# A change to a kernel

A Trainium2 kernel in raw Bass. Each change is traced through the code before it is run; then its result is given, and at the end why.

## The inputs

From the reference program:

~~~python
D_MODEL = 1024
BATCH = 1
SEQ = 256
DEPTH = 2
GRID_W = 64
CTX_LEN = 256
N_MIXERS = 4
QBLOCK = 128
ROPE_BASE = 10000.0
LN_EPS = 1e-5
RMS_EPS = 1e-6
NEG_INF = -1e30
DEEPNORM_ALPHA = (2.0 * DEPTH) ** 0.25
DEEPNORM_BETA = (8.0 * DEPTH) ** -0.25
MLA_HEADS = 16
MLA_NOPE_DIM = 64
MLA_ROPE_DIM = 32
MLA_V_DIM = 64
MLA_Q_LORA = 384
MLA_KV_LORA = 256
NA_HEADS = 16
NA_HEAD_DIM = 64
NA_ROWS = 8
NA_COLS = 16
NA_QCOLS = 16
NA_KCOLS = 32
DIFF_HEADS = 8
DIFF_HEAD_DIM = 64
SWA_HEADS = 16
SWA_KV_HEADS = 4
SWA_HEAD_DIM = 64
SWA_WINDOW = 128
FFN_HIDDEN = 2816
FFN_CONV = 3
DEPTH_2 = 1
NSA_HEADS = 8
NSA_KV_GROUPS = 2
NSA_HEAD_DIM = 64
NSA_HEADS_PER_GROUP = NSA_HEADS // NSA_KV_GROUPS
NSA_WIDTH = NSA_HEADS * NSA_HEAD_DIM
NSA_KV_WIDTH = NSA_KV_GROUPS * NSA_HEAD_DIM
CMP_LEN = 32
CMP_STRIDE = 16
SLC_LEN = 64
SLC_TOPN = 16
WINDOW = 512
Q_BLOCK = 128
ROPE_THETA = 500000.0
ROPE_DIM = NSA_HEAD_DIM // 4
HG_HEADS = 4
HG_KEY_DIM = 128
HG_VAL_DIM = 128
HG_CHUNK = 64
def setup_inputs(seed=0):
    out = dict(first_inputs(seed))
    for name, value in second_inputs(seed + 1).items():
        if name != "x":
            out[name + "_2"] = value
    return out
def setup_inputs(seed=0):
    import zlib
    import numpy as np
    out = dict(_drawn_inputs(seed))
    spreads = {}
    factors = {'ada_b': 3.008,
     'ffn_conv_b': 8.0,
     'mla_q_norm': 8.0,
     'mla_kv_norm': 8.0,
     'na_rpb': 8.0,
     'attn_norm_2': 3.861,
     'hg_norm_2': 4.019,
     'ffn_norm_2': 2.801,
     'b_grp_2': 7.201,
     'b_rtr_2': 4.775,
     'final_norm_2': 26.945,
     'cmp_pos_2': 8.0}
    for name, (base, spread) in spreads.items():
        noise = np.random.default_rng([zlib.crc32(name.encode()), seed]).standard_normal(out[name].shape)
        drawn = base * np.exp(spread * noise) if base else spread * noise
        out[name] = jnp.asarray(drawn.astype(out[name].dtype))
    for name, factor in factors.items():
        out[name] = (out[name] * factor).astype(out[name].dtype)
    return out
~~~

## The kernel

This version passes the check below. Parts that the changes do not touch are left out, as marked.

~~~python
import math
from contextlib import ExitStack
import numpy as np
import concourse.bass as bass
from concourse import mybir
F32 = mybir.dt.float32
ACT = mybir.ActivationFunctionType
ALU = mybir.AluOpType
AX = mybir.AxisListType
P = 128
D = 1024
KT = D // P
CTX = 256
LAT = 256
T = CTX + LAT
DEPTH = 2
ALPHA = (2.0 * DEPTH) ** 0.25
# ... lines 18 to 20 left out
GRID_W = 64
MLA_H, DN, DR, DV = 16, 64, 32, 64
QK = DN + DR
QL, KVL = 384, 256
QLT, KVT = QL // P, KVL // P
# ... lines 26 to 28 left out
NSA_PAIRS = 4
NCMP = 15
HG = 4
EXPERTS, GROUPS, PER_GROUP = 32, 4, 8
# ... lines 33 to 38 stand in the diff
        ("ln1_g", DEPTH * KT), ("ln1_b", DEPTH * KT), ("ln2_g", DEPTH * KT), ("ln2_b", DEPTH * KT),
        ("conv_w", DEPTH * 3 * 2 * FT), ("conv_b", DEPTH * 2 * FT),
        ("q_norm", QLT), ("kv_norm", KVT), ("attn_norm", KT), ("ffn_norm", KT),
        ("hg_lb", 2 * HG), ("hg_norm", 1), ("cmp_pos", 32),
        ("w_gate24", KT * 24), ("w_route", KT * 36), ("b_route", 36), ("final_norm", D)]
VOFF, _at = {}, 0
for _n, _w in VECS:
    VOFF[_n] = (_at, _w)
    _at += _w
NVEC = _at
LEVELS = [64, 32, 16, 8, 4, 2, 1]
# ... lines 50 to 56 stand in the diff
    _at += _w
NCONST = _at
# ... lines 59 to 65 stand in the diff
          ("proj", 7, 6144), ("cmp", 2, 4096), ("branch", 2, 4096), ("w_out", 2, 4096),
          ("moe", 2 * EXPERTS, 6144)]
FIRST, _at = {}, 0
for _n, _c, _w in STREAM:
    FIRST[_n] = _at
    _at += _c
CHUNKS = {n: c for n, c, _ in STREAM}
def each(k):
# ... lines 74 to 80 stand in the diff
    "proj": ("proj_tile_done", each(6)), "cmp": ("cmp_used", each(1)),
    "branch": ("branch_done", lambda c: KT), "w_out": ("w_out_y_ready", each(4)),
    "moe": (None, None),
}
class Kernel:
# ... lines 86 to 91 stand in the diff
        self.norm_counts = {w: (0, 0, 0) for w in self.norms}
        self.flips = {"pe": 0, "dve": 0}
        self.outs = {"pe": 0, "dve": 0}
    def sem(self, name):
        if name not in self.sems:
            self.sems[name] = self.ctx.enter_context(self.nc.semaphore(name))
        return self.sems[name]
    def vec(self, name, i=0, n=None):
        off, w = VOFF[name]
        return self.V[:, off + i:off + (w if n is None else i + n)]
    def con(self, name, i=0, n=None):
        off, w = COFF[name]
        return self.C[:, off + i:off + (w if n is None else i + n)]
    def phase_end(self, eng, who):
        self.phases[who] += 1
        eng.drain().then_inc(self.phase_done, 1)
        eng.wait_ge(self.phase_done, 3 * self.phases[who])
    def link(self, eng, who, ins):
        self.links[who] += 1
        s = self.chain[who]
        ins.then_inc(s, 1)
        eng.wait_ge(s, self.links[who])
    def chunks(self, pe, name, body, count=None, start=0):
        g0 = FIRST[name] + start
        n = (CHUNKS[name] if count is None else count)
        turns = n // 2
        if turns >= 2:
            with pe.Fori(0, turns) as it:
                for s in range(2):
                    g = g0 + s
                    pe.wait_ge(self.w_loaded[g % 2], it * 16 + 16 * (g // 2 + 1))
                    body(it * 2 + s + start, self.ring[g % 2])
            done = 2 * turns
        else:
            done = 0
        for j in range(done, n):
            g = g0 + j
            pe.wait_ge(self.w_loaded[g % 2], 16 * (g // 2 + 1))
            body(j + start, self.ring[g % 2])
    def counted(self, eng, n, body):
# ... lines 132 to 134 left out
        if n % 2:
            body(n - 1)
    def build(self):
        nc = self.nc
        with ExitStack() as ctx:
# ... lines 140 to 142 left out
            self.ring = [sb(f"ring{i}", [P, SLOT]) for i in range(RING)]
            self.H = sb("residual", [P, KT, T])
            self.A = sb("layer_input", [P, KT, T])
            arena = sb("arena", [P, FT * T + 32 * LAT + KT * T])
            self.arena = arena[:, :]
            self.B = arena[:, 0:FT * T]
            self.N = arena[:, FT * T:FT * T + 32 * LAT]
            self.X = arena[:, FT * T + 32 * LAT:]
# ... lines 151 to 153 left out
            self.ADA = sb("ada", [P, DEPTH, 48, 2])
            self.S = sb("stats", [P, 256])
            self.R = sb("rstd", [P, T])
            self.bank = [ctx.enter_context(nc.psum_tensor(f"bank{i}", [P, 512], F32)) for i in range(8)]
            self.w_loaded = [self.sem(f"w_loaded{i}") for i in range(RING)]
            self.phase_done = self.sem("phase_done")
            self.chain = {"dve": self.sem("dve_link"), "act": self.sem("act_link")}
            self.const_in, self.bias_in = self.sem("const_in"), self.sem("bias_in")
# ... lines 162 to 180 stand in the diff
                self.sync_program(sp)
    def stages(self):
        return [self.ada, self.modulate_first, self.mla_in, self.mla_heads, self.mla_out,
                lambda w, e: self.ffn(w, e, 0), self.na_heads, self.na_out,
                lambda w, e: self.ffn(w, e, 1),
                self.proj, self.compress, self.nsa_heads, self.hgrn, self.branches,
# ... lines 187 to 195 stand in the diff
                sp.dma_start(self.ring[s][:, 0:width], w[j]).then_inc(self.w_loaded[s], 16)
            first = 0
            if g0 == 0:
                for j in range(RING):
                    load(j, j, j)
                first = RING
            while first < min(n, RING):
                g = g0 + first - RING
                before = max((m for m in FIRST if FIRST[m] <= g), key=FIRST.get)
                sem, upto = CHUNK_USED[before]
                sp.wait_ge(self.sem(sem), upto(g - FIRST[before]))
                load(first, (g0 + first) % 2, g0 + first)
# ... lines 208 to 210 left out
            if turns >= 2:
                with sp.Fori(0, turns) as it:
                    for s in range(2):
                        g = g0 + first + s
                        if name == "moe":
                            sem = ("moe_a_used", "moe_down_done")[s]
                            sp.wait_ge(self.sem(sem), it + 1)
                        else:
                            sp.wait_ge(self.sem(sem), upto(it * 2 + (first + s - RING)))
                        load(it * 2 + first + s, g % 2, g)
                first += 2 * turns
# ... lines 222 to 227 stand in the diff
            self.late("sp", sp)
        sp.wait_ge(self.sem("result_ready"), 1)
        sp.dma_start(self.out.rearrange("a (t p) d -> p (a t) d", p=P),
                     self.result()).then_inc(self.sem("result_out"), 16)
        sp.wait_ge(self.sem("result_out"), 16)
    def mm(self, pe, out, lhs, rhs):
        for k, (a, b) in enumerate(zip(lhs, rhs)):
            last = pe.matmul(out, a, b, start=(k == 0), stop=(k == len(lhs) - 1))
        return last
    def norm(self, who, eng, c0, write, src=None, tiles=KT, centre=True, dim=D, eps=LN_EPS, sq=None):
        w = T - c0
        src = src or (lambda k: self.H[:, k, c0:T])
        xc = self.X[:, :].rearrange("p (k t) -> p k t", k=KT)
        sq = sq or (lambda k: self.A[:, k, c0:T])
# ... lines 242 to 249 left out
        if who == "pe":
            if centre:
                self.mm(eng, mu, [self.con("mean")] * tiles, [src(k) for k in range(tiles)])\
# ... lines 253 to 293 left out
    def project_residual(self, who, eng, name, rhs, nk, per_chunk, gate, layer, segs):
# ... lines 295 to 298 left out
        if who == "pe":
            def body(j, slot):
                for s in range(per_chunk):
                    oc = j * per_chunk + s
                    first_two = isinstance(oc, int) and oc < 2
                    if not first_two:
                        eng.wait_ge(y_used, oc - 1)
                    o = s % 2
                    m = self.mm(eng, self.bank[o][:, 0:w],
                                [slot[:, (s * nk + k) * P:(s * nk + k + 1) * P] for k in range(nk)],
                                [rhs(k) for k in range(nk)])
                    m.then_inc(y_ready, 1)
            for j in range(CHUNKS[name]):
                g = FIRST[name] + j
                eng.wait_ge(self.w_loaded[g % 2], 16 * (g // 2 + 1))
                body(j, self.ring[g % 2])
        if who == "dve":
            tmp = self.X[:, 0:w]
            for oc in range(tiles):
# ... lines 318 to 323 left out
                for seg in segs:
                    part = slice(CTX * seg - c0, CTX * seg - c0 + 256)
                    last = eng.tensor_scalar(tmp[:, part], y[:, part],
                                             self.ADA[:, layer, gate * KT + oc, seg:seg + 1], None, ALU.mult)
                self.link(eng, who, last)
                last = eng.scalar_tensor_tensor(out=self.H[:, oc, c0:T], in0=self.H[:, oc, c0:T],
# ... lines 330 to 333 left out
    def flip(self, who, eng, src, dst, tiles, rows, name):
        n0 = self.flips.get(who, 0)
        self.flips[who] = n0 + tiles
        turned, copied = self.sem("turned"), self.sem("turned_copied")
        if who == "pe":
            for k in range(tiles):
                if n0 + k >= 2:
                    eng.wait_ge(copied, n0 + k - 1)
                for t in range(rows):
                    last = eng.transpose(self.bank[(n0 + k) % 2][:, t * P:(t + 1) * P], src(t, k),
                                         self.con("ident"))
                last.then_inc(turned, 1)
        if who == "dve":
            for k in range(tiles):
# ... lines 348 to 378 stand in the diff
        b = self.B
        v = {}
        at = 0
        for name, n in (("cq", QLT * T), ("ckv", KVT * T), ("kpe", T), ("kpr", LAT),
                        ("q0", T), ("q1", T), ("qr0", LAT), ("qr1", LAT), ("qt0", LAT), ("qt1", LAT),
                        ("kt0", T), ("kt1", T), ("v0", 4 * DV), ("v1", 4 * DV)):
# ... lines 385 to 387 left out
        v["p"] = self.X[:, 0:1536]
        v["pt"] = self.X[:, 1536:3072]
        v["o"] = self.A[:, :, :].rearrange("p k t -> p (k t)").rearrange("p (t d) -> p t d", t=4)
        return v
    def mla_in(self, who, eng):
        v = self.mla_views()
        cq = v["cq"].rearrange("p (k t) -> p k t", k=QLT)
        ckv = v["ckv"].rearrange("p (k t) -> p k t", k=KVT)
        if who == "pe":
            g = FIRST["mla_in"]
            eng.wait_ge(self.w_loaded[g % 2], 16 * (g // 2 + 1))
            slot = self.ring[g % 2]
            for m in range(6):
                wd = P if m < 5 else QK
                last = self.mm(eng, self.bank[m][0:wd, :],
                               [slot[:, m * D + k * wd:m * D + (k + 1) * wd] for k in range(KT)],
                               [self.A[:, k, :] for k in range(KT)])
# ... lines 405 to 414 left out
        def scaled(dst, gain):
            def write(k, x, r):
                self.link(eng, who, eng.tensor_tensor(x, x, r, ALU.mult))
                self.link(eng, who, eng.tensor_scalar(dst[:, k, :], x, self.vec(gain, k, 1), None, ALU.mult))
            return write
        sq = lambda k: self.A[:, k, :]
        self.norm(who, eng, 0, scaled(cq, "q_norm"), src=lambda k: cq[:, k, :], tiles=QLT, centre=False,
                  dim=QL, eps=RMS_EPS, sq=sq)
        self.norm(who, eng, 0, scaled(ckv, "kv_norm"), src=lambda k: ckv[:, k, :], tiles=KVT, centre=False,
                  dim=KVL, eps=RMS_EPS, sq=sq)
        if who == "pe":
            eng.matmul(self.bank[2][0:QK, 0:LAT], self.con("rot_mla")[0:QK, :], v["kpe"][0:QK, CTX:T],
                       start=True, stop=True)
        self.phase_end(eng, who)
        if who == "dve":
            r = slice(DN, QK)
            self.link(eng, who, eng.tensor_tensor(v["kpr"][r, :], self.bank[2][r, 0:LAT],
                                                  self.con("sin_mla")[r, :], ALU.mult))
            self.link(eng, who, eng.tensor_tensor(v["kt0"][r, CTX:T], v["kpe"][r, CTX:T],
                                                  self.con("cos_mla")[r, :], ALU.mult))
# ... lines 435 to 440 left out
    def mla_heads(self, who, eng):
        v = self.mla_views()
        names = ("proj_done", "q_copied", "kv_copied", "rot_done", "rotated", "scored", "max_ready",
# ... lines 444 to 449 stand in the diff
        p, pt = v["p"], v["pt"].rearrange("p (b q) -> p b q", q=P)
        ptiles = [p[:, 0:256], p[:, 256:512], p[:, 512:1024], p[:, 1024:1536]]
        mx, nb, rs, rc = [[self.S[:, 64 + 16 * e + 4 * n:64 + 16 * e + 4 * n + 4] for e in range(2)]
                          for n in range(4)]
        bank = self.bank
        g0 = FIRST["mla_head"]
        def pe_project(h, e):
            slot = self.ring[(g0 + e) % 2]
            eng.wait_ge(self.w_loaded[(g0 + e) % 2], (h - e) * 8 + 16 * ((g0 + e) // 2 + 1))
            if isinstance(h, int) and h == 0:
# ... lines 460 to 463 left out
            self.mm(eng, bank[0][0:QK, :], [slot[:, k * QK:(k + 1) * QK] for k in range(QLT)],
                    [cq[:, k, :] for k in range(QLT)])
            o = QLT * QK
            self.mm(eng, bank[1][0:DN, :], [slot[:, o + k * DN:o + (k + 1) * DN] for k in range(KVT)],
                    [ckv[:, k, :] for k in range(KVT)])
            o += KVT * DN
            for t in range(4):
                last = self.mm(eng, bank[2][:, t * DV:(t + 1) * DV],
# ... lines 472 to 477 stand in the diff
            eng.matmul(bank[2][0:QK, 256:512], self.con("rot_mla")[0:QK, :], v[f"q{e}"][0:QK, CTX:T],
                       start=True, stop=True).then_inc(s["rot_done"], 1)
            eng.wait_ge(s["o_used"], h + 1)
            q, qr, k = v[f"q{e}"], v[f"qr{e}"], v[f"kt{e}"]
            for t in range(2):
                last = eng.matmul(bank[3][:, t * 256:(t + 1) * 256], q[0:QK, t * P:(t + 1) * P],
# ... lines 484 to 489 stand in the diff
                eng.matmul(bank[4 + t][:, CTX:T], qr[0:QK, t * P:(t + 1) * P], k[0:QK, CTX:T],
                           start=True, stop=True).then_inc(s["scored"], 1)
        def pe_tail(h, e):
            for n, (b, tile0, blocks) in enumerate(((6, 0, 4), (7, 2, 4), (3, 3, 4))):
                eng.wait_ge(s["exp_done"], 4 * h + (2, 3, 4)[n])
                for j in range(blocks):
                    src = ptiles[j // 2][:, (j % 2) * P:(j % 2 + 1) * P] if n == 0 \
# ... lines 497 to 502 stand in the diff
            for t in range(4):
                bl = ((0, 1), (2, 3), (4, 5, 6, 7), (8, 9, 10, 11))[t]
# ... lines 505 to 510 stand in the diff
            eng.wait_ge(s["q_copied"], h + 1)
            eng.tensor_tensor(v[f"qt{e}"][0:QK, :], v[f"q{e}"][0:QK, CTX:T], self.con("cos_mla")[0:QK, :],
                              ALU.mult).then_inc(link, 1)
        def dve_max(h, e):
            eng.wait_ge(s["rot_done"], h + 1)
            eng.tensor_tensor(v[f"qr{e}"][0:QK, :], bank[2][0:QK, 256:512], self.con("sin_mla")[0:QK, :],
                              ALU.mult).then_inc(link, 1)
            eng.wait_ge(link, self.mla_links(h, 0))
            eng.tensor_tensor(v[f"qr{e}"][0:QK, :], v[f"qr{e}"][0:QK, :], v[f"qt{e}"][0:QK, :],
                              ALU.add).then_inc(s["rotated"], 1)
            eng.wait_ge(s["scored"], 3 * h + 1)
            eng.tensor_reduce(mx[e][:, 0:2], bank[3][:, :].rearrange("p (t k) -> p t k", t=2), AX.X, ALU.max)
            for t in range(2):
                eng.wait_ge(s["scored"], 3 * h + 2 + t)
                last = eng.tensor_reduce(mx[e][:, 2 + t:3 + t], bank[4 + t][:, :], AX.X, ALU.max)
            last.then_inc(link, 1)
            eng.wait_ge(link, self.mla_links(h, 1))
            eng.tensor_scalar(nb[e], mx[e], -scale, None, ALU.mult).then_inc(s["max_ready"], 1)
        def dve_tail(h, e):
            eng.wait_ge(s["exp_done"], 4 * h + 4)
            eng.reciprocal(rc[e], rs[e]).then_inc(link, 1)
            eng.wait_ge(s["turned"], 3 * h + 2)
            eng.tensor_copy(v["pt"][:, 512:1024], bank[7][:, :]).then_inc(s["pt_dve"], 1)
            eng.wait_ge(s["o_done"], h + 1)
            eng.wait_ge(link, self.mla_links(h, 2))
# ... lines 536 to 541 stand in the diff
            eng.copy(v[f"v{e}"], bank[2][:, 0:256]).then_inc(s["kv_copied"], 1)
        def act_exp(h, e):
            eng.wait_ge(s["max_ready"], h + 1)
            src = [bank[3][:, 0:256], bank[3][:, 256:512], bank[4][:, :], bank[5][:, :]]
            for t in range(4):
                eng.activation(ptiles[t], src[t], ACT.Exp, bias=nb[e][:, t:t + 1], scale=scale,
# ... lines 548 to 550 left out
            eng.copy(v["pt"][:, 0:512], bank[6][:, :]).then_inc(s["pt_act"], 1)
            eng.wait_ge(s["turned"], 3 * h + 3)
            eng.copy(v["pt"][:, 1024:1536], bank[3][:, :]).then_inc(s["pt_act"], 1)
        steps = {"pe": (pe_project, pe_scores, pe_tail), "dve": (dve_project, dve_max, dve_tail),
# ... lines 555 to 567 stand in the diff
                middle(u, e)
                project(u + 1, 1 - e)
                tail(u, e)
        for u in (n - 2, n - 1):
            middle(u, u % 2)
            if u + 1 < n:
                project(u + 1, (u + 1) % 2)
            tail(u, u % 2)
    def mla_out(self, who, eng):
        v = self.mla_views()
        o = v["o"]
        oT = self.B[:, 0:KT * T].rearrange("p (k t) -> p k t", k=KT)
        self.flip(who, eng, lambda t, k: o[:, t, k * P:(k + 1) * P], lambda k: oT[:, k, :], KT, 4, "mla")
        self.project_residual(who, eng, "mla_o", lambda k: oT[:, k, :], KT, 4, 2, 0, (0, 1))
        self.layer_norm(who, eng, 0, "ln1_g", "ln1_b", 0)
    def ffn(self, who, eng, layer):
        segs = (0, 1) if layer == 0 else (1,)
# ... lines 585 to 587 left out
        self.modulate(who, eng, layer, 3, 4, segs)
        name = f"ffn{layer}_"
        up_done, up_used, gate_in, gate_out, hid_done = \
            [self.sem(name + x) for x in ("up_done", "up_used", "gate_in", "gate_out", "hid_done")]
        link = self.sem(name + "link")
        hid = self.B[:, :].rearrange("p (f t) -> p f t", f=FT)
# ... lines 594 to 596 left out
        if who == "pe":
            def body(j, slot):
                for e in range(2):
                    f = j * 2 + e
                    if not (isinstance(j, int) and j == 0):
                        eng.wait_ge(up_used, f - 1)
                    for x in range(2):
                        m = 2 * x + e
                        last = self.mm(eng, self.bank[2 * e + x][:, 0:w],
                                       [slot[:, (m * KT + k) * P:(m * KT + k + 1) * P] for k in range(KT)],
                                       [self.A[:, k, c0:T] for k in range(KT)])
                    last.then_inc(up_done, 1)
            g = FIRST[f"ffn_in{layer}"]
            eng.wait_ge(self.w_loaded[g % 2], 16 * (g // 2 + 1))
# ... lines 611 to 649 left out
        if who == "act":
            with eng.Fori(0, FT // 2) as it:
                for e in range(2):
                    f = it * 2 + e
                    eng.wait_ge(up_used, f + 1)
                    eng.activation(sg[e], u[e][1], ACT.Silu).then_inc(gate_out, 1)
# ... lines 656 to 669 left out
    def na_heads(self, who, eng):
# ... lines 671 to 674 left out
        link = self.sem("na_link")
        bank = self.bank
        scale = 64 ** -0.5
        g0 = FIRST["na_pair"]
        sc = self.X[:, 0:4 * T].rearrange("p (n k) -> p n k", n=4)
# ... lines 680 to 684 left out
        mx, nb, rs, rc = [[self.S[:, 64 + 16 * e + 4 * n:64 + 16 * e + 4 * n + 4] for e in range(2)]
                          for n in range(4)]
        pt_bank = (7, 3, 4, 5)
        if who == "dve":
            eng.wait_ge(self.bias_in, 64)
# ... lines 690 to 695 left out
        def pe_project(u, e):
            slot = self.ring[(g0 + e) % 2]
            eng.wait_ge(self.w_loaded[(g0 + e) % 2], (u - e) * 8 + 16 * ((g0 + e) // 2 + 1))
# ... lines 699 to 738 left out
        def dve_max(u, e):
# ... lines 740 to 747 left out
            eng.tensor_reduce(mx[e], sc, AX.X, ALU.max).then_inc(link, 1)
            eng.wait_ge(link, 2 * u + 1)
            eng.tensor_scalar(nb[e], mx[e], -1.0, None, ALU.mult).then_inc(s["max_ready"], 1)
# ... lines 751 to 776 left out
        steps = {"pe": (pe_project, pe_scores, pe_tail), "dve": (dve_project, dve_max, dve_tail),
# ... lines 778 to 794 left out
        self.norm(who, eng, CTX, write, centre=False, eps=RMS_EPS)
    def tile2(self, t, n=1):
        return self.B[:, t * LAT:(t + n) * LAT]
    def proj(self, who, eng):
        self.rms_to_input(who, eng, "attn_norm")
        done, used = self.sem("proj_tile_done"), self.sem("proj_tile_used")
        if who == "pe":
            def body(j, slot):
                for t in range(6):
                    if not (isinstance(j, int) and j == 0):
                        eng.wait_ge(used, j * 6 + t - 5)
                    last = self.mm(eng, self.bank[t][:, 0:LAT],
                                   [slot[:, (t * KT + k) * P:(t * KT + k + 1) * P] for k in range(KT)],
                                   [self.A[:, k, CTX:T] for k in range(KT)])
                    last.then_inc(done, 1)
            g = FIRST["proj"]
            eng.wait_ge(self.w_loaded[g % 2], 16 * (g // 2 + 1))
# ... lines 812 to 817 left out
        if who == "dve":
            with eng.Fori(0, CHUNKS["proj"]) as j:
                for t in range(6):
                    eng.wait_ge(done, j * 6 + t + 1)
                    eng.tensor_copy(self.B[:, bass.ds(j * (6 * LAT) + t * LAT, LAT)], self.bank[t][:, 0:LAT])\
                        .then_inc(used, 1)
# ... lines 824 to 845 left out
    def compress(self, who, eng):
        v = self.nsa_views()
        bank = self.bank
# ... lines 849 to 851 left out
        if who == "dve":
            for x, tile in enumerate((T_CK, T_CV)):
                rows = self.tile2(tile).rearrange("p (n b) -> p n b", b=16)
# ... lines 855 to 863 left out
        if who == "pe":
            for x in range(2):
                g = FIRST["cmp"] + x
                eng.wait_ge(self.w_loaded[g % 2], 16 * (g // 2 + 1))
                slot = self.ring[g % 2]
# ... lines 869 to 909 left out
    def nsa_heads(self, who, eng):
# ... lines 911 to 913 left out
        link = self.sem("nsa_link")
        bank = self.bank
        scale = 64 ** -0.5
        qz = [v["qz0"], v["qz1"]]
        sc, p = [v["s0"], v["s1"]], [v["p0"], v["p1"]]
# ... lines 919 to 922 left out
        mx, nb, rs, fc = [[self.S[:, 64 + 32 * e + 6 * n:64 + 32 * e + 6 * n + 6] for e in range(2)]
# ... lines 924 to 930 left out
        with eng.Fori(0, NSA_PAIRS) as it:
# ... lines 932 to 963 left out
            if who == "dve":
# ... lines 965 to 968 left out
                for e in range(2):
# ... lines 970 to 980 left out
                    eng.tensor_scalar(nb[e], mx[e], -1.0, None, ALU.mult).then_inc(s["max_ready"], 1)
# ... lines 982 to 1018 left out
    def hgrn(self, who, eng):
        v = self.nsa_views()
        bank = self.bank
        af = self.A[:, :, :].rearrange("p k t -> p (k t)")
        logf, K, E, KL = [af[:, 1024 * i:1024 * (i + 1)] for i in range(4)]
        QL = self.X[:, 0:1024]
# ... lines 1025 to 1159 left out
    def branches(self, who, eng):
# ... lines 1161 to 1165 left out
        done, used = self.sem("branch_done"), self.sem("branch_used")
        bank = self.bank
        mixed = self.B[:, 0:KT * LAT].rearrange("p (k t) -> p k t", k=KT)
        tmp = self.X[:, 0:LAT]
        if who == "pe":
            g = FIRST["branch"]
            for s in range(2):
                eng.wait_ge(self.w_loaded[(g + s) % 2], 16 * ((g + s) // 2 + 1))
            for oc in range(KT):
                if oc >= 2:
                    eng.wait_ge(used, oc - 1)
                for s, r in enumerate((oT, oh)):
                    slot = self.ring[(g + s) % 2]
# ... lines 1179 to 1182 left out
        if who == "dve":
            for oc in range(KT):
# ... lines 1185 to 1187 left out
                eng.tensor_tensor(mixed[:, oc, :], bank[2 * (oc % 2) + 1][:, 0:LAT], self.tile2(T_MH + oc),
                                  ALU.mult).then_inc(used, 1)
                eng.wait_ge(used, oc + 1)
# ... lines 1191 to 1310 left out
    def moe(self, who, eng):
# ... lines 1312 to 1316 left out
        link = self.sem("moe_link")
        bank = self.bank
# ... lines 1319 to 1337 left out
                ins = eng.tensor_tensor(gm[:, t, :, :], self.con("slot").unsqueeze(1).to_broadcast([P, 2, SLOTS]),
                                        rank[:, t, bass.ds(pair * 2, 2)].unsqueeze(2).to_broadcast([P, 2, SLOTS]),
                                        ALU.is_equal)
            ins.then_inc(s["g_ready"], 1)
        if who == "pe":
            for b in range(4, 8):
                eng.matmul(bank[b][:, :], v["zero"][:, 0:P], v["zero"], start=True, stop=False,
                           skip_group_check=True)
            eng.nop().then_inc(s["scattered"], 1)
            gather(1)
            with eng.Fori(0, EXPERTS // 2) as i:
                for e in range(2):
# ... lines 1350 to 1353 left out
                    eng.wait_ge(self.w_loaded[g % 2], x * 16 + 16 * (g // 2 + 1))
                    def both(b, k, rhs, start, stop):
                        for half in range(2):
                            r = slice(64 * half, 64 * half + 64)
                            last = eng.matmul(bank[b][r, 0:256], xe[:, k, 64 * e:64 * e + 64],
                                              rhs[:, half * 256:half * 256 + 256], start=start, stop=stop,
                                              skip_group_check=True)
# ... lines 1361 to 1366 left out
                    eng.wait_ge(self.w_loaded[(g + 1) % 2], x * 16 + 16 * ((g + 1) // 2 + 1))
# ... lines 1368 to 1389 left out
                    for f in range(FET):
                        for h in range(2):
                            grp = h if e == 0 else 1 - h
                            o = 4 * FE + f * D + h * 512
                            last = eng.matmul(bank[2][64 * grp:64 * grp + 64, :],
                                              hidt[:, f % 2, (f // 2) * 64:(f // 2) * 64 + 64],
                                              sb_[:, o:o + 512], start=(f == 0), stop=(f == FET - 1),
                                              skip_group_check=True)
# ... lines 1398 to 1404 left out
            for b in range(4, 8):
                eng.matmul(bank[b][:, :], v["zero"][:, 0:P], v["zero"], start=False, stop=True,
                           skip_group_check=True)
        if who == "act":
# ... lines 1409 to 1412 left out
            with eng.Fori(0, EXPERTS // 2) as i:
                for e in range(2):
                    eng.wait_ge(s["up_done"], i * 2 + e + 1)
                    eng.activation(v["sg"], bank[0][:, 0:256], ACT.Silu).then_inc(s["silu_done"], 1)
# ... lines 1417 to 1460 left out
    def late(self, who, eng):
# ... lines 1462 to 1465 left out
        bank = self.bank
        g = FIRST["moe"]
        slot = self.ring[g % 2], self.ring[(g + 1) % 2]
        if who == "sp":
            with eng.Fori(0, EXPERTS) as e:
                eng.wait_ge(self.sem("late_free"), e + 1)
                for i in range(2):
                    eng.dma_start(slot[i][:, :], self.W["moe"][e * 2 + i]).then_inc(loaded[i], 16)
# ... lines 1474 to 1482 left out
        with eng.Fori(0, EXPERTS) as e:
            if who == "pe":
# ... lines 1485 to 1507 left out
                eng.drain().then_inc(self.sem("late_free"), 1)
            if who == "act":
                for f in range(FET):
                    eng.wait_ge(up_done, e * 4 + f + 1)
                    eng.activation(sg[:, f, :], bank[f][:, 0:LAT], ACT.Silu).then_inc(silu_done, 1)
# ... lines 1513 to 1530 left out
        bank = self.bank
# ... lines 1532 to 1562 left out
def constants():
# ... lines 1564 to 1578 left out
    row, col = (tok // GRID_W).astype(np.float32), (tok % GRID_W).astype(np.float32)
    ang = np.concatenate([row[:, None] * inv, col[:, None] * inv], -1).T.astype(np.float32)
    cos, sin = np.ones((P, LAT)), np.zeros((P, LAT))
    for h in range(2):
        cos[DN + 16 * h:DN + 16 * h + 16] = np.cos(ang)
        sin[DN + 16 * h:DN + 16 * h + 16] = np.sin(ang)
    c["rot_mla"], c["cos_mla"], c["sin_mla"] = rotation([DN], DR // 2, QK), cos, sin
    inv = (500000.0 ** (-np.arange(8, dtype=np.float32) / np.float32(8))).astype(np.float32)
# ... lines 1587 to 1591 left out
    qc, kc = i % GRID_W, np.arange(LAT) % GRID_W
# ... lines 1593 to 1601 left out
    for t in range(2):
        n = np.arange(16)
        ok = (16 * n + 31)[None, :] <= (i + P * t)[:, None]
        ok &= (n < NCMP)[None, :]
        m[:, 384 + 16 * t:400 + 16 * t] = np.where(ok, 0.0, NEG)
        keep[:, 16 * t:16 * t + 16] = ok
    c["nsa_mask"], c["cmp_keep"] = m, keep
    s, t = i[:, None], i[None, :]
# ... lines 1610 to 1615 stand in the diff
    c["first8"] = np.broadcast_to(8.0 - np.arange(8), (P, 8))
    out = np.zeros((P, NCONST), np.float32)
    for n, w in CONSTS:
        out[:, COFF[n][0]:COFF[n][0] + w] = c[n]
    return out
def tiled(w, tiles_per_chunk):
    k, n = w.shape
    w = w.reshape(k // P, P, n // P // tiles_per_chunk, tiles_per_chunk, P)
    return np.ascontiguousarray(w.transpose(2, 1, 3, 0, 4)).reshape(w.shape[2], P, -1)
def columns(v):
# ... lines 1626 to 1632 stand in the diff
    W["mla_in"] = np.concatenate(
# ... lines 1634 to 1640 stand in the diff
        W[f"ffn_in{i}"] = u.transpose(3, 1, 2, 4, 0, 5).reshape(FT // 2, P, -1)
        W[f"ffn_out{i}"] = tiled(a["ffn_w_out"][i], 2)
    W["na_pair"] = a["na_w_qkv"][0].reshape(KT, P, 3, NA_PAIRS, P).transpose(3, 1, 2, 0, 4)\
        .reshape(NA_PAIRS, P, -1)
    W["na_o"] = tiled(a["na_w_o"][0], 4)
    w = a["w_in_2"][0]
    q = w[:, :512].reshape(D, 2, 4, 64).transpose(0, 2, 1, 3).reshape(D, 512)
    W["proj"] = tiled(np.concatenate([q, w[:, 512:1280], w[:, 1304:]], 1), 6)
    cmp = np.zeros((2, P, 32, P), np.float32)
    for x, n in enumerate(("w_cmp_k_2", "w_cmp_v_2")):
        c = a[n][0].reshape(32, 64, 64).transpose(1, 0, 2)
        cmp[x, 0:64, :, 0:64] = c
        cmp[x, 64:128, :, 64:128] = c
    W["cmp"] = cmp.reshape(2, P, -1)
    W["branch"] = np.concatenate([tiled(a["w_br_nsa_2"][0], 8), tiled(a["w_br_hg_2"][0], 8)])
    W["w_out"] = tiled(a["w_out_2"][0], 4)
    g, u = [a[n][0].reshape(EXPERTS, KT, P, FE).transpose(0, 2, 1, 3).reshape(EXPERTS, P, -1)
            for n in ("w_gate_2", "w_up_2")]
    dn = a["w_down_2"][0].reshape(EXPERTS, FET, P, D).transpose(0, 2, 1, 3).reshape(EXPERTS, P, -1)
    W["moe"] = np.concatenate([g, u, dn], 2).reshape(EXPERTS, P, 2, SLOT).transpose(0, 2, 1, 3)\
        .reshape(2 * EXPERTS, P, SLOT)
    v = {}
    v["cvec"] = np.stack([columns(a["c_ctx"]), columns(a["c"][0])], 2).reshape(P, -1)
    for n in ("ada_b", "ln1_g", "ln1_b", "ln2_g", "ln2_b"):
# ... lines 1665 to 1672 left out
    w = np.concatenate([a["w_grp_2"][0], a["w_rtr_2"][0]], 1)
    v["w_route"] = w.reshape(KT, P, 36).transpose(1, 0, 2).reshape(P, -1)
    v["b_route"] = np.broadcast_to(np.concatenate([a["b_grp_2"][0], a["b_rtr_2"][0]]), (P, 36))
    v["final_norm"] = np.broadcast_to(a["final_norm_2"], (P, D))
    vec = np.zeros((P, NVEC), np.float32)
    for n, wd in VECS:
        vec[:, VOFF[n][0]:VOFF[n][0] + wd] = v[n]
    xT = np.concatenate([a["ctx"][0], a["x"][0]]).T.reshape(KT, P, T).transpose(1, 0, 2)
# ... lines 1681 to 1687 left out
    return W, vec, np.ascontiguousarray(xT), nab.reshape(4, GRID_W, 16, LAT)
def kernel(**inputs):
    import concourse.bacc as _bacc
    from concourse.bass_utils import run_bass_kernel_spmd as _run
    weights, vectors, x_t, na_bias = lay_out({k: np.asarray(v) for k, v in inputs.items()})
    nc = _bacc.Bacc("TRN2", target_bir_lowering=False, num_devices=1)
    arrays = {"in_vectors": vectors, "in_constants": constants(), "in_x_t": x_t, "in_na_bias": na_bias}
    arrays |= {"w_" + n: weights[n] for n, _, _ in STREAM}
    arrays = {n: np.ascontiguousarray(v) for n, v in arrays.items()}
    d = {n: nc.dram_tensor(n, v.shape, F32, kind="ExternalInput").ap() for n, v in arrays.items()}
# ... lines 1698 to 1703 stand in the diff
~~~

## The check

Each version is built for the chip and then run in the instruction-level simulator with its race detector on. The run must end, and the outputs must be finite and agree with the reference within bounds. A version can fail by a data race, a semaphore race, a deadlock, NaN or inf, wrong values, a read of memory that it has not written, or a refusal by the build. The simulator fills memory that was never written with NaN and refuses most reads of bytes that still belong to an earlier tile.

## Change 1, to the kernel above

~~~diff
--- before.py
+++ after.py
@@ -33,6 +33,7 @@
 FE = 512
 SLOTS = 64
 FET = FE // P
+DEBUG, STOP = {}, None
 SLOT = 6144
 RING = 2
 VECS = [("cvec", KT * 2), ("ada_b", DEPTH * 48),
@@ -50,7 +51,7 @@
 CONSTS = [("ident", P), ("ones", P), ("mean", P), ("rot_mla", QK), ("cos_mla", LAT), ("sin_mla", LAT),
           ("rot_nsa", P), ("cos_nsa", LAT), ("sin_nsa", LAT), ("na_mask", LAT),
           ("nsa_mask", 416), ("cmp_keep", 32), ("level_mask", (len(LEVELS) + 1) * P), ("scan_keep", LAT),
-          ("first4", GROUPS), ("first8", PER_GROUP), ("before", P), ("slot", SLOTS)]
+          ("fold", 2), ("first4", GROUPS), ("first8", PER_GROUP), ("before", P), ("slot", SLOTS)]
 COFF, _at = {}, 0
 for _n, _w in CONSTS:
     COFF[_n] = (_at, _w)
@@ -59,7 +60,10 @@
 T_Q, T_CK, T_CV, T_SK, T_SV, T_WK, T_WV, T_HQ, T_HF, T_HI, T_HGATE, T_MN, T_MH = \
     0, 4, 5, 6, 7, 8, 9, 10, 14, 18, 22, 26, 34
 NPROJ = 42
-STREAM = [("ada", 16, 6144), ("mla_in", 1, 5 * D + 8 * QK), ("mla_head", 16, 544), ("mla_o", 2, 4096),
+HEAD_W = QLT * QK + KVT * (DN + DV)
+ADA_FIRST, ADA_TILES = 4 * 4, 5
+STREAM = [("ada", 4, KT * 512), ("mla_in", 1, 5 * D + 8 * QK),
+          ("mla_head", 16, HEAD_W + KT * ADA_TILES * P), ("mla_o", 2, 4096),
           ("ffn_in0", 11, 4096), ("ffn_out0", 4, 5632),
           ("na_pair", NA_PAIRS, 3072), ("na_o", 2, 4096),
           ("ffn_in1", 11, 4096), ("ffn_out1", 4, 5632),
@@ -74,7 +78,7 @@
     return lambda c: c * k + k
 CHUNK_USED = {
     "ada": ("ada_used", each(1)), "mla_in": ("mla_in_used", each(1)),
-    "mla_head": ("mla_proj_done", each(1)), "mla_o": ("mla_o_y_ready", each(4)),
+    "mla_head": ("ada_rows", each(1)), "mla_o": ("mla_o_y_ready", each(4)),
     "ffn_in0": ("ffn0_up_done", each(2)), "ffn_out0": ("ffn_out0_y_ready", each(2)),
     "na_pair": ("na_proj_done", each(1)), "na_o": ("na_o_y_ready", each(4)),
     "ffn_in1": ("ffn1_up_done", each(2)), "ffn_out1": ("ffn_out1_y_ready", each(2)),
@@ -86,6 +90,7 @@
     def __init__(self, nc, W, vec, const, xT, na_bias, out):
         self.nc, self.W, self.vec_d, self.const_d, self.xT, self.nab_d, self.out = \
             nc, W, vec, const, xT, na_bias, out
+        self.debug, self.stop = {}, None
         self.phases = {"pe": 0, "act": 0, "dve": 0}
         self.links = {"act": 0, "dve": 0}
         self.norms = {"pe": 0, "act": 0, "dve": 0}
@@ -162,19 +167,21 @@
             block = ctx.enter_context(nc.Block())
             @block.tensor
             def _(pe):
+                if self.debug: pe.wait_ge(self.sem("dbg_init"), 1)
                 self.run("pe", pe)
             @block.scalar
             def _(act):
+                if self.debug: act.wait_ge(self.sem("dbg_init"), 1)
                 act.dma_start(self.V[:, :], self.vec_d).then_inc(self.const_in, 16)
                 act.dma_start(self.C[:, :], self.const_d).then_inc(self.const_in, 16)
                 act.dma_start(self.H[:, :, :], self.xT).then_inc(self.const_in, 16)
-                nb = self.N[:, :].rearrange("p (t h k) -> p t h k", t=2, h=16)
-                for row in range(4):
-                    part = slice(64 * (row % 2), 64 * (row % 2) + 64)
-                    act.dma_start(nb[part, row // 2, :, :], self.nab_d[row]).then_inc(self.bias_in, 16)
                 self.run("act", act)
             @block.vector
             def _(dve):
+                if self.debug:
+                    for t in (self.X, self.B, self.N, self.S, self.A, self.H, self.ADA):
+                        dve.memset(t if isinstance(t, bass.AP) else t[:], 0.0)
+                    dve.drain().then_inc(self.sem("dbg_init"), 1)
                 self.run("dve", dve)
             @block.sync
             def _(sp):
@@ -187,9 +194,14 @@
                 self.router, self.moe, self.final]
     def run(self, who, eng):
         st = self.stages()
+        st = st[:self.stop]
         for stage in st:
             stage(who, eng)
     def sync_program(self, sp):
+        last = None
+        if self.stop is not None:
+            last = ["ada", "ada", "mla_in", "mla_head", "mla_o", "ffn_out0", "na_pair", "na_o", "ffn_out1",
+                    "proj", "cmp", "cmp", "cmp", "w_out", "w_out", "moe", "moe"][self.stop - 1]
         for name, n, width in STREAM:
             w, g0 = self.W[name], FIRST[name]
             def load(j, s, g):
@@ -222,6 +234,16 @@
             for j in range(first, n):
                 sp.wait_ge(self.sem(sem), upto(j - RING))
                 load(j, (g0 + j) % 2, g0 + j)
+            if name == last:
+                break
+        if self.stop is not None:
+            sp.wait_ge(self.phase_done, 3 * self.phases["pe"])
+            sp.wait_ge(self.bias_in, 64)
+            for name, ap in (("H", self.H), ("A", self.A), ("X", self.X), ("B", self.B), ("N", self.N), ("ADA", self.ADA), ("S", self.S)):
+                if name in self.debug:
+                    sp.dma_start(self.debug[name], ap if isinstance(ap, bass.AP) else ap[:]).then_inc(self.sem("dbg"), 16)
+            sp.wait_ge(self.sem("dbg"), 16 * len(self.debug))
+            return
         sp.wait_ge(self.phase_done, self.flag_phase)
         n = sp.value_load(self.overflow[0:1, 0:1])
         with sp.If(n != 0):
@@ -348,31 +370,62 @@
                 eng.wait_ge(turned, n0 + k + 1)
                 eng.tensor_copy(dst(k), self.bank[(n0 + k) % 2][:, 0:rows * P]).then_inc(copied, 1)
         self.phase_end(eng, who)
+    def silu(self):
+        return self.X[:, 3712:3712 + 32 * KT].rearrange("p (k c) -> p k c", k=KT)
+    def ada_group_rows(self, pe, bank, weights, width):
+        cs = self.silu()
+        for r in range(2):
+            for grp in range(4):
+                k = 4 * r + grp
+                last = pe.matmul(bank[32 * grp:32 * grp + 32, 0:width], cs[:, k, :], weights(k),
+                                 start=(r == 0), stop=(r == 1), skip_group_check=True)
+        return last
     def ada(self, who, eng):
-        silu_ready = self.sem("silu_ready")
-        cs = self.S[:, 0:2 * KT]
+        silu_ready, used, copied = [self.sem(x) for x in ("silu_ready", "ada_used", "ada_copied")]
+        flat = self.ADA[:, :, :, :].rearrange("p l m s -> p (l m) s")
+        n = ADA_FIRST
+        if who == "dve":
+            eng.memset(self.silu(), 0.0).then_inc(silu_ready, 1)
         if who == "act":
             eng.wait_ge(self.const_in, 48)
-            eng.activation(cs, self.vec("cvec"), ACT.Silu).then_inc(silu_ready, 1)
-        if who == "pe":
             eng.wait_ge(silu_ready, 1)
-            def body(j, slot):
-                for t in range(6):
-                    last = self.mm(eng, self.bank[0][:, bass.ds(j * 12 + 2 * t, 2)],
-                                   [slot[:, (t * KT + k) * P:(t * KT + k + 1) * P] for k in range(KT)],
-                                   [cs[:, 2 * k:2 * k + 2] for k in range(KT)])
-                last.then_inc(self.sem("ada_used"), 1)
-            self.chunks(eng, "ada", body)
-        self.phase_end(eng, who)
-        if who == "dve":
+            eng.activation(self.silu()[:, :, 0:2], self.vec("cvec").rearrange("p (k s) -> p k s", s=2), ACT.Silu)\
+                .then_inc(silu_ready, 1)
+        if who == "pe":
+            eng.wait_ge(silu_ready, 2)
+            for j in range(CHUNKS["ada"]):
+                g = FIRST["ada"] + j
+                eng.wait_ge(self.w_loaded[g % 2], 16 * (g // 2 + 1))
+                slot = self.ring[g % 2]
+                self.ada_group_rows(eng, self.bank[j][:, :], lambda k: slot[:, k * 512:(k + 1) * 512], 512)\
+                    .then_inc(used, 1)
+            for j in range(CHUNKS["ada"]):
+                eng.wait_ge(copied, j + 1)
+                for t in range(4):
+                    eng.matmul(self.bank[4][:, (4 * j + t) * 2:(4 * j + t) * 2 + 2],
+                               self.X[:, j * 512 + t * P:j * 512 + (t + 1) * P], self.con("fold"),
+                               start=True, stop=True)
+        if who == "dve":
+            for j in range(CHUNKS["ada"]):
+                eng.wait_ge(used, j + 1)
+                eng.tensor_copy(self.X[:, j * 512:(j + 1) * 512], self.bank[j][:, :]).then_inc(copied, 1)
+        self.phase_end(eng, who)
+        if who == "dve":
+            b = self.vec("ada_b", 0, n).unsqueeze(2).to_broadcast([P, n, 2])
+            self.link(eng, who, eng.tensor_tensor(
+                flat[:, 0:n, :], self.bank[4][:, 0:2 * n].rearrange("p (m s) -> p m s", s=2), b, ALU.add))
+            sc = flat[:, KT:2 * KT, :]
+            self.link(eng, who, eng.tensor_scalar(sc, sc, 1.0, None, ALU.add))
+        self.phase_end(eng, who)
+    def ada_rest(self, who, eng):
+        if who == "dve":
+            n = DEPTH * 48 - ADA_FIRST
             flat = self.ADA[:, :, :, :].rearrange("p l m s -> p (l m) s")
-            b = self.vec("ada_b").unsqueeze(2).to_broadcast([P, DEPTH * 48, 2])
-            self.link(eng, who, eng.tensor_tensor(
-                flat, self.bank[0][:, 0:DEPTH * 96].rearrange("p (m s) -> p m s", s=2), b, ALU.add))
-            for m in (1, 4):
-                sc = self.ADA[:, :, m * KT:(m + 1) * KT, :]
+            b = self.vec("ada_b", ADA_FIRST, n).unsqueeze(2).to_broadcast([P, n, 2])
+            self.link(eng, who, eng.tensor_tensor(flat[:, ADA_FIRST:, :], flat[:, ADA_FIRST:, :], b, ALU.add))
+            for layer, m in ((0, 4), (1, 1), (1, 4)):
+                sc = self.ADA[:, layer, m * KT:(m + 1) * KT, :]
                 self.link(eng, who, eng.tensor_scalar(sc, sc, 1.0, None, ALU.add))
-        self.phase_end(eng, who)
     def modulate_first(self, who, eng):
         self.modulate(who, eng, 0, 0, 1, (0, 1))
     def mla_views(self):
@@ -444,6 +497,11 @@
                  "exp_done", "turned", "pt_act", "pt_dve", "o_done", "o_used")
         s = {n: self.sem("mla_" + n) for n in names}
         link = self.sem("mla_link")
+        ada_rows, ada_copied = self.sem("ada_rows"), self.sem("ada_rows_copied")
+        rows = self.X[:, 3072:3072 + ADA_TILES * P]
+        half = ADA_TILES * P // 2
+        fold_at = slice(half, half + 2 * ADA_TILES)
+        flat = self.ADA[:, :, :, :].rearrange("p l m s -> p (l m s)")
         scale = QK ** -0.5
         cq = v["cq"].rearrange("p (k t) -> p k t", k=QLT)
         ckv = v["ckv"].rearrange("p (k t) -> p k t", k=KVT)
@@ -472,6 +530,19 @@
                                [ckv[:, k, t * P:(t + 1) * P] for k in range(KVT)],
                                [slot[:, o + k * DV:o + (k + 1) * DV] for k in range(KVT)])
             last.then_inc(s["proj_done"], 1)
+        def pe_ada_half(e, x):
+            o = HEAD_W + x * half
+            slot = self.ring[(g0 + e) % 2]
+            return self.ada_group_rows(eng, bank[5 + 2 * x][:, :],
+                                       lambda k: slot[:, o + k * 2 * half:o + k * 2 * half + half], half)
+        def pe_ada_fold():
+            for t in range(ADA_TILES):
+                last = eng.matmul(bank[5][:, half + 2 * t:half + 2 * t + 2], rows[:, t * P:(t + 1) * P],
+                                  self.con("fold"), start=True, stop=True)
+            return last
+        def dve_ada_copy():
+            eng.tensor_copy(rows[:, 0:half], bank[5][:, 0:half])
+            eng.tensor_copy(rows[:, half:2 * half], bank[7][:, 0:half]).then_inc(ada_copied, 1)
         def pe_scores(h, e):
             eng.wait_ge(s["q_copied"], h + 1)
             eng.wait_ge(s["kv_copied"], 2 * h + 2)
@@ -484,6 +555,7 @@
                                   k[0:QK, 0:CTX], start=True, stop=True)
             last.then_inc(s["scored"], 1)
             eng.wait_ge(s["rotated"], h + 1)
+            eng.wait_ge(ada_copied, h + 1)
             for t in range(2):
                 eng.matmul(bank[4 + t][:, 0:CTX], q[0:QK, CTX + t * P:CTX + (t + 1) * P], k[0:QK, 0:CTX],
                            start=True, stop=True)
@@ -497,6 +569,12 @@
                         else ptiles[tile0][:, j * P:(j + 1) * P]
                     last = eng.transpose(bank[b][:, j * P:(j + 1) * P], src, self.con("ident"))
                 last.then_inc(s["turned"], 1)
+            last_head = isinstance(h, int) and h == MLA_H - 1
+            fold = pe_ada_fold()
+            if last_head:
+                fold.then_inc(ada_rows, 1)
+            else:
+                pe_ada_half(1 - e, 0)
             vv = v[f"v{e}"].rearrange("p (t d) -> p t d", t=4)
             eng.wait_ge(s["pt_act"], 2 * h + 2)
             eng.wait_ge(s["pt_dve"], h + 1)
@@ -505,6 +583,8 @@
                 last = self.mm(eng, bank[4][:, t * DV:(t + 1) * DV], [pt[:, b, :] for b in bl],
                                [vv[:, i, :] for i in range(len(bl))])
             last.then_inc(s["o_done"], 1)
+            if not last_head:
+                pe_ada_half(1 - e, 1).then_inc(ada_rows, 1)
         def dve_project(h, e):
             eng.wait_ge(s["proj_done"], h + 1)
             eng.tensor_copy(v[f"q{e}"][0:QK, :], bank[0][0:QK, :]).then_inc(s["q_copied"], 1)
@@ -536,6 +616,11 @@
             eng.tensor_tensor(v["o"][:, :, bass.ds(h * DV, DV)],
                               bank[4][:, 0:256].rearrange("p (t d) -> p t d", t=4),
                               rc[e].unsqueeze(2).to_broadcast([P, 4, DV]), ALU.mult).then_inc(s["o_used"], 1)
+            eng.wait_ge(ada_rows, h + 2)
+            eng.tensor_copy(flat[:, bass.ds(2 * ADA_FIRST + h * 2 * ADA_TILES, 2 * ADA_TILES)],
+                            bank[5][:, fold_at])
+            if not (isinstance(h, int) and h == MLA_H - 1):
+                dve_ada_copy()
         def act_project(h, e):
             eng.wait_ge(s["proj_done"], h + 1)
             eng.copy(v[f"kt{e}"][0:DN, :], bank[1][0:DN, :]).then_inc(s["kv_copied"], 1)
@@ -555,13 +640,29 @@
                  "act": (act_project, act_exp, act_tail)}[who]
         if who == "dve":
             eng.nop().then_inc(s["o_used"], 1)
-        self.pipelined(eng, MLA_H, *steps)
+        if who == "act":
+            nb = self.N[:, :].rearrange("p (t h k) -> p t h k", t=2, h=16)
+            for row in range(4):
+                part = slice(64 * (row % 2), 64 * (row % 2) + 64)
+                eng.dma_start(nb[part, row // 2, :, :], self.nab_d[row]).then_inc(self.bias_in, 16)
+        def prologue():
+            if who == "pe":
+                pe_ada_half(0, 0)
+                pe_ada_half(0, 1).then_inc(ada_rows, 1)
+            if who == "dve":
+                eng.wait_ge(ada_rows, 1)
+                dve_ada_copy()
+        self.pipelined(eng, MLA_H, *steps, prologue)
+        self.phase_end(eng, who)
+        self.ada_rest(who, eng)
         self.phase_end(eng, who)
     @staticmethod
     def mla_links(h, which):
         return h * 4 + (2, 3, 4 if isinstance(h, int) and h == MLA_H - 1 else 5)[which]
-    def pipelined(self, eng, n, project, middle, tail):
+    def pipelined(self, eng, n, project, middle, tail, prologue=None):
         project(0, 0)
+        if prologue:
+            prologue()
         with eng.Fori(0, n // 2 - 1) as it:
             for e in range(2):
                 u = it * 2 + e
@@ -1610,6 +1711,7 @@
     masks = [(s // (2 * v) == t // (2 * v)) & (s // v % 2 == 0) & (t // v % 2 == 1) for v in LEVELS]
     c["level_mask"] = np.concatenate(masks + [s == t], 1)
     c["scan_keep"] = np.broadcast_to((tok % 64 != 0), (P, LAT))
+    c["fold"] = i[:, None] % 32 == np.arange(2)
     c["before"] = i[:, None] < i[None, :]
     c["slot"] = np.broadcast_to(np.arange(SLOTS), (P, SLOTS))
     c["first4"] = np.broadcast_to(4.0 - np.arange(4), (P, 4))
@@ -1626,7 +1728,10 @@
     return np.asarray(v).reshape(-1, P).T
 def lay_out(a):
     W = {}
-    W["ada"] = np.concatenate([tiled(a["ada_w"][i], 6) for i in range(DEPTH)])
+    w = np.concatenate([a["ada_w"][i] for i in range(DEPTH)], 1).reshape(KT, P, -1)
+    n = ADA_FIRST * P
+    W["ada"] = w[:, :, :n].reshape(KT, P, 4, 512).transpose(2, 1, 0, 3).reshape(4, P, -1)
+    ada = w[:, :, n:].reshape(KT, P, MLA_H, ADA_TILES * P).transpose(2, 1, 0, 3).reshape(MLA_H, P, -1)
     w = a["mla_w_in"][0]
     pe = np.zeros((D, QK), np.float32)
     pe[:, DN:] = w[:, QL + KVL:]
@@ -1634,7 +1739,7 @@
         [tiled(w[:, :QL + KVL], 5)[0], pe.reshape(KT, P, QK).transpose(1, 0, 2).reshape(P, -1)], 1)[None]
     q = a["mla_w_qb"][0].reshape(QLT, P, MLA_H, QK).transpose(2, 1, 0, 3).reshape(MLA_H, P, -1)
     kv = a["mla_w_kvb"][0].reshape(KVT, P, MLA_H, 2, DN).transpose(2, 1, 3, 0, 4).reshape(MLA_H, P, -1)
-    W["mla_head"] = np.concatenate([q, kv], 2)
+    W["mla_head"] = np.concatenate([q, kv, ada], 2)
     W["mla_o"] = tiled(a["mla_w_o"][0], 4)
     for i in range(DEPTH):
         u = a["ffn_w_in"][i].reshape(KT, P, 2, FT // 2, 2, P)
@@ -1698,6 +1803,9 @@
     out = nc.dram_tensor("out", (1, LAT, D), F32, kind="ExternalOutput").ap()
     program = Kernel(nc, {n: d["w_" + n] for n, _, _ in STREAM}, d["in_vectors"], d["in_constants"],
                      d["in_x_t"], d["in_na_bias"], out)
+    if DEBUG:
+        program.debug = {n: nc.dram_tensor("dbg_" + n, sh, F32, kind="ExternalOutput").ap() for n, sh in DEBUG.items()}
+        program.stop = STOP
     program.build()
     r = _run(nc, [arrays], core_ids=[0])
     return r.results[0]["out"]
~~~

### Trace

1. Hunks in order.
 - `DEBUG, STOP = {}, None`; a `fold` constant 2 wide.
 - STREAM: `ada` becomes 4 chunks of 4096; `mla_head` becomes 544 + 5120 = 5664 wide. CHUNK_USED for `mla_head` moves from `mla_proj_done` to `ada_rows`.
 - Debug branches at build, run and sync; bias DMAs leave the start of the ACT program.
 - `silu`, `ada_group_rows`, `ada` and `ada_rest`: X[0:2048], X[3712:3968], banks 0-4, `silu_ready`, `ada_used`, `ada_copied`.
 - `mla_heads`: X[3072:3712], banks 5 and 7, `ada_rows`, `ada_rows_copied`; bias DMAs land here; a prologue; an extra phase.
 - `c["fold"]` and host layouts of `ada` and `mla_head`.

2. Debug paths. `self.debug` is `{}` and `self.stop` is None, so `st[:None]` keeps all stages, `last` stays None, and no `dbg_init` wait is emitted.

3. Space and sizes. A slot holds 6144 words; 5664 and 4096 fit. Named tiles come to 179968 bytes per partition without vectors and constants. Vectors are 2130 words (8520 bytes); constants grow from 3820 to 3822 words (15288 bytes). The sum is 203776 of about 212992, with a few allocation lines left out. Growth is 8 bytes.

4. Slot parity and load counts. FIRST is now ada 0, mla_in 4, mla_head 5, mla_o 21; formerly 0, 16, 17, 33. Every shift is 12, so parities hold. Head 0 sits at g = 5, slot 1, and waits for 16*(5//2+1) = 48: loads g = 1, 3, 5. Head 1 at g = 6, slot 0, waits for 64: g = 0, 2, 4, 6. Both agree.

5. Stream waits. Ada chunk 2 waits `ada_used` 1 and chunk 3 waits 2. mla_in reuses chunk 2's slot after `ada_used` 3. Head 0 waits `ada_used` 4 and head 1 waits `mla_in_used` 1. Head chunk j waits `ada_rows` >= j-1. Does that cover all reads of chunk j-2? The prologue's second half raises `ada_rows` to 1 after chunk 0; tail(h)'s second half on chunk h+1 raises it to h+2. So chunk c is finished at c+1, after its projection in PE order, and the Trainium skill (TensorE) says matmuls complete in program order. mla_o waits 15, then 16 from tail(14). Closed.

6. `ada` start. DVE `eng.memset(self.silu(), 0.0).then_inc(silu_ready, 1)` precedes ACT's `wait_ge(silu_ready, 1)`; ACT's own increment comes later, so nothing else can meet that wait. PE waits 2, which implies ACT passed `const_in` 48, so `fold` is loaded. The ACT input is `p (k s)`, matching the host stack [P, KT, 2].

7. Group rows. For r = 0, groups 0-3 each start a 32-partition quadrant; for r = 1 the same quadrants accumulate k = 4..7. Does a start in one quadrant clear another's bits? The Trainium skill's PSUM page makes the zero region bank × quadrants written, so no. Output starts 0/32/64/96 are legal column tiles, and 512 fp32 fills one bank. The 30 padding columns per k are zero, so all 128 rows are finite. `fold` has ones where i%32 equals s, hence the [128, 2] product sums the four partial rows.

8. `ada` banks. PE fills banks 0..3; DVE copies bank j after `used` j+1 into X[j*512:]; PE folds after `copied` j+1 into bank 4, columns 0..31. The PE never returns to banks 0-3 there, and no two engines meet on bank 4 before `phase_end`. Sixteen tiles cover shift and scale of layer 0; `flat[:, KT:2*KT, :]` gets its 1.0.

9. Does silu survive to tail(14)? p and pt take X[0:3072], rows X[3072:3712], silu X[3712:3968] of 4096. The mla_in norms use the 3 and 2 tiles of `cq` and `ckv`, which lie in B; `sq` is A. The bodies of norm and modulate are left out; no printed line reaches X above 3712 before `mla_out`.

10. Head loop, first trip. PE: project(0), then halves into bank 5[0:320] and bank 7[0:320], `ada_rows` = 1. DVE waits 1 and copies to rows, `ada_rows_copied` = 1. Before them the printed mla_in `phase_end` follows the norms, and later printed DVE reads are of bank 2. Scores(0) waits `ada_copied` 1 before filling banks 4 and 5.

11. Tail(0) on PE. Transposes wait `exp_done` 2, 3, 4, so bank 5 has been read by ACT, and by DVE before `max_ready`. Fold writes bank 5[320:330] from rows, ordered by the wait in scores. Then half 0 of chunk 1 writes bank 5[0:320]. Does its start destroy the fold? Only bits clear; the data at 320..329 stays. Half 1 targets bank 7, which DVE reads in `tensor_copy(v["pt"][:, 512:1024], bank[7]...)`; PE has waited `pt_dve` h+1. `ada_rows` becomes 2.

12. Tail(0) on DVE. After o, it waits `ada_rows` 2, copies bank 5[320:330] to flat columns 32..41, then copies both halves to rows. Can rows be overwritten while fold reads them? Fold precedes the increment on PE. The first rows copy carries no increment, but the Trainium skill has VectorE strict FIFO, and the second copy carries it. Scores(1) waits 2 before bank 5 is rewritten; bank 7 is rewritten later still.

13. Middle and last trips. h = 7: `ada_rows` 9, rows hold chunk 7, flat columns 32+70..111. Tail(14) works on chunk 15 and gives 16. Tail(15): fold alone gives 17, DVE waits 17, writes columns 182..191 of 192, and copies no rows. The weights of chunk h+1 were waited for by project(h+1), which precedes tail(h) both in the loop and in the epilogue.

14. Deadlock question. PE scores(h+1) needs DVE tail(h), which needs PE tail(h); PE tail(h) needs `pt_act` and `pt_dve`, both issued before DVE's new wait. The SP load of chunk h+2 needs `ada_rows` h+1 from tail(h-1), and project(h+2) comes later. No cycle. `mla_links` counts are untouched, since the new copies do not increment `link`.

15. `ada_rest` follows a drained `phase_end`; it adds bias to 80 tiles and 1.0 to (0,4), (1,1), (1,4), with `link` between. Gate 2 is first used in `mla_out`, after the second `phase_end`. Host layout: (16, P, KT, 640) matches offset HEAD_W + k*640 + x*320.

16. Bias DMAs now start in `mla_heads`; `na_heads` still waits `bias_in` 64, and the printed stages between do not use N. The extra phase counts equally on all three engines; the line setting `flag_phase` is left out.

17. Weighing. No fault found on printed lines. The riskiest access is the half into bank 7 while DVE may read the transposes; `eng.wait_ge(s["pt_dve"], h + 1)` closes it. Bank 5 is closed by `ada_copied` and `exp_done`. The expectation is a pass; what remains is unseen scratch use of X.

Verdict before the run: it passes the check (chance of passing: 84 in 100).

### Result

The version was refused by the build.

~~~text
AssertionError: activation bias partition size mismatch: AP[0] has 2 partitions, AP[1] has 128 partitions
  line 199, in run: stage(who, eng)
  line 655, in mla_heads: self.pipelined(eng, MLA_H, *steps, prologue)
  line 669, in pipelined: middle(u, e)
  line 632, in act_exp: eng.activation(ptiles[t], src[t], ACT.Exp, bias=nb[e][:, t:t + 1], scale=scale,
~~~

## Trying a fix

The message says that an activation's bias has 2 partitions where its other operand has 128, in `act_exp`. `nb` is first bound to two lists' worth of `[P, 4]` slices of `self.S`, and `act_exp` reads it as a closure variable when it is called. For `who == "act"`, the added line `nb = self.N[:, :].rearrange("p (t h k) -> p t h k", t=2, h=16)` rebinds that same name before `self.pipelined`. Then `nb[e]` picks partition e of the bias table and drops that dimension, so the leading one is t = 2, against 128 rows of `ptiles[t]`. DVE's trace never runs the rebinding. At the start of the ACT program the name was local and harmless. The repair here keeps the softmax bias and the DMA view under separate names; renaming the newcomer leaves every reader alone. No other added printed binding in `mla_heads` reuses a name its closures read.

~~~diff
--- before.py
+++ after.py
@@ -642,8 +642,8 @@
             eng.nop().then_inc(s["o_used"], 1)
         if who == "act":
-            nb = self.N[:, :].rearrange("p (t h k) -> p t h k", t=2, h=16)
+            bias_table = self.N[:, :].rearrange("p (t h k) -> p t h k", t=2, h=16)
             for row in range(4):
                 part = slice(64 * (row % 2), 64 * (row % 2) + 64)
-                eng.dma_start(nb[part, row // 2, :, :], self.nab_d[row]).then_inc(self.bias_in, 16)
+                eng.dma_start(bias_table[part, row // 2, :, :], self.nab_d[row]).then_inc(self.bias_in, 16)
         def prologue():
             if who == "pe":
~~~

With the rename, `nb[e][:, t:t + 1]` is again a 128-partition column of `self.S`, and the four DMAs still fill N and raise `bias_in` to 64. No count, space total or order changes. The refusal came before any simulation, so a second fault could be hidden: scratch use of X over the silu columns in left-out lines, or the matmul outputs starting at partition 96. The printed waits on banks 5 and 7 hold, so a pass is likely. Chance of passing: 85 in 100.

The patched version passed the check.

The run confirms that the rename cures the fault for the check, and the check found no second fault behind it; the patched version was not run on a chip. Nothing of the change is given up, and no wait or order is added. The words "two lists' worth of `[P, 4]` slices" are false: the comprehension `for e in range(2)` makes `nb` one list of two slices.

## Why change 1 failed

The deciding rule is Python's: a nested function looks up an enclosing function's variable when it is called, so the last binding before `self.pipelined` counts for `act_exp`. The rule that the bias must match in partitions comes from the message. Before the change the same assignment stood inside the `@block.scalar` function, where `nb` was a separate local.

On a chip. The build refuses this version, so no program exists and nothing reaches a chip.

The trace in hindsight. Step 16 visited the moved bias DMAs but examined only `bias_in` and the use of N. It never asked what the name `nb` already meant in the function that received the lines. Step 1 likewise listed them only as leaving the start of the ACT program and as "bias DMAs land here". Three printed lines, read together, give the fault: `mx, nb, rs, rc =` near the top of `mla_heads`, the new `nb = self.N...` ahead of `self.pipelined`, and `bias=nb[e][:, t:t + 1]` in `act_exp`. Step 17 found no fault on printed lines although these lines hold one, so its expectation of a pass was false, and what remained was not only unseen scratch use of X.

The load counts of step 4 and the trips and column ranges of step 13 recount correctly.

To carry over. When a block moves into a function with nested closures, check each name it assigns against names already bound there, and trace which binding every closure sees when it is called for each engine. Recompute the operand's shape from that binding.
